# A change to a kernel

A Trainium2 kernel in Tile. Each change is traced through the code before it is run; then its result is given, and at the end why.

## The inputs

From the reference program:

~~~python
D_MODEL = 1024
BATCH = 1
SEQ = 1024
DEPTH = 1
GRID_W = 64
CTX_LEN = 256
D_MIX = D_MODEL
D_ATTN = D_MIX // 2
D_CONV = D_MIX - D_ATTN
HEAD_DIM = 64
N_HEADS = D_ATTN // HEAD_DIM
WIN_H = 8
WIN_W = 16
CONV_K = 3
ROPE_THETA = 10000.0
RMS_EPS = 1e-6
SPLIT_POINTS = (D_ATTN, 2 * D_ATTN, 3 * D_ATTN, 4 * D_ATTN,
                4 * D_ATTN + D_CONV, 4 * D_ATTN + 2 * D_CONV, 4 * D_ATTN + 3 * D_CONV)
D_IN = 4 * D_ATTN + 4 * D_CONV
kernel_name = "hybrid_natten_shortconv_dit_block"
_drawn_inputs = setup_inputs
def setup_inputs(seed: int = 0) -> dict:
    key = jax.random.key(seed)
    ks = jax.random.split(key, 14)
    f32 = jnp.float32
    x = jax.random.normal(ks[0], (BATCH, SEQ, D_MODEL), f32)
    c = jax.random.normal(ks[1], (BATCH, D_MODEL), f32)
    ctx = jax.random.normal(ks[2], (BATCH, CTX_LEN, D_MODEL), f32)
    c_ctx = jax.random.normal(ks[3], (D_MODEL,), f32)
    w_ada = jax.random.normal(ks[4], (DEPTH, D_MODEL, 3 * D_MODEL), f32) * (0.5 * D_MODEL ** -0.5)
    b_ada = jax.random.normal(ks[5], (DEPTH, 3 * D_MODEL), f32) * 0.01
    norm_g = 1.0 + 0.1 * jax.random.normal(ks[6], (DEPTH, D_MODEL), f32)
    w_in = jax.random.normal(ks[7], (DEPTH, D_MODEL, D_IN), f32) * D_MODEL ** -0.5
    q_norm_g = 1.0 + 0.1 * jax.random.normal(ks[8], (DEPTH, HEAD_DIM), f32)
    k_norm_g = 1.0 + 0.1 * jax.random.normal(ks[9], (DEPTH, HEAD_DIM), f32)
    rpb = 0.1 * jax.random.normal(ks[10], (DEPTH, N_HEADS, 2 * WIN_H - 1, 2 * WIN_W - 1), f32)
    conv_w = jax.random.normal(ks[11], (DEPTH, CONV_K, D_CONV), f32) * CONV_K ** -0.5
    conv_b = 0.01 * jax.random.normal(ks[12], (DEPTH, D_CONV), f32)
    w_out = jax.random.normal(ks[13], (DEPTH, D_MIX, D_MODEL), f32) * D_MIX ** -0.5
    return {"x": x, "c": c, "ctx": ctx, "c_ctx": c_ctx, "w_ada": w_ada, "b_ada": b_ada,
            "norm_g": norm_g, "w_in": w_in, "q_norm_g": q_norm_g, "k_norm_g": k_norm_g,
            "rpb": rpb, "conv_w": conv_w, "conv_b": conv_b, "w_out": w_out}
def setup_inputs(seed=0):
    import zlib
    import numpy as np
    out = dict(_drawn_inputs(seed))
    spreads = {}
    factors = {'ctx': 6.223,
     'b_ada': 7.052,
     'q_norm_g': 8.0,
     'k_norm_g': 8.0,
     'rpb': 50.423,
     'conv_b': 36.693}
    for name, (base, spread) in spreads.items():
        noise = np.random.default_rng([zlib.crc32(name.encode()), seed]).standard_normal(out[name].shape)
        drawn = base * np.exp(spread * noise) if base else spread * noise
        out[name] = __import__('jax').numpy.asarray(drawn.astype(out[name].dtype))
    for name, factor in factors.items():
        out[name] = (out[name] * factor).astype(out[name].dtype)
    return out
~~~

## The kernel

This version passes the check below. Parts that the changes do not touch are left out, as marked.

~~~python
from contextlib import ExitStack
import numpy as np
import concourse.bacc as bacc
import concourse.bass as bass
import concourse.tile as tile
from concourse import mybir
from concourse.bass_utils import run_bass_kernel_spmd
F32 = mybir.dt.float32
F32R = mybir.dt.float32r
BF16 = mybir.dt.bfloat16
AF = mybir.ActivationFunctionType
ALU = mybir.AluOpType
AX = mybir.AxisListType
PSUM = bass.MemoryType.PSUM
DRAM = bass.MemoryType.DRAM
P = 128
D = 1024
T = 1024
L = 256
KT = D // P
GW, GH = 64, 16
NB = 8
NH, HD = 8, 64
NPAIR = NH // 2
# ... lines 25 to 31 stand in the diff
    nc = tc.nc
    strict = []
    class ordered:
        def __init__(self, engine):
            self.engine, self.last = engine, None
        def __getattr__(self, name):
            emit = getattr(self.engine, name)
            if self not in strict or name == "dma_start" and self is not sp:
# ... lines 40 to 48 left out
    sp = ordered(nc.sync)
    def sbuf(name, side=None, bufs=1):
# ... lines 51 to 56 left out
        pe.matmul(ps, ah, bl, start=False, stop=False)
        pe.matmul(ps, al, bh, start=False, stop=last)
        return i
    chunk_anchor = []
    def behind(ins, anchor):
        tc.add_manual_dep(ins.ins, anchor.ins.name,
                          mybir.DependencyInfo(mybir.DependencyClass.NoSync, mybir.DependencyReason.DATA),
                          reason="filler")
# ... lines 65 to 72 stand in the diff
    g_d = dr.tile([1, D], F32, name="g_d")
    rope_d = dr.tile([P, 2048], F32, name="rope_d")
    rs_d = many("rs_d", NPAIR, [2, 2, 512])
    z_d = many("z_d", NPAIR, [P, T])
    q_d = many("q_d", NPAIR, [P, 2, 4, 2, 256])
    k_d = many("k_d", NPAIR, [P, 4, 2, 256])
    v_d = many("v_d", NPAIR, [P, 2, 2, NB + 2, HD + 1])
    kc_d = many("kc_d", NPAIR, [P, 2, L])
    ri_d = many("ri_d", NPAIR, [2, T])
    cp = es.enter_context(sbuf("cp"))
    ci = cp.tile([P, P + 2], F32, name="ci")
    ident = ci[:, 0:P]
    vec = cp.tile([P, P], F32, name="vec")
    nvec = vecs.shape[0]
    sp.dma_start(vec[:nvec], vecs)
    sp.dma_start(ci, cst[:, 0:P + 2])
# ... lines 89 to 93 left out
    act.copy(oner[:, 0:1], few[:, 4:5])
# ... lines 95 to 106 left out
    def place(k, shape, dtype, name):
        return hpool.tile(shape, dtype, name=name, tag=f"h{k}")
    def more_h(ks):
        for k in ks:
            t = place(k, [P, 2, T], F32R, f"h{k}")
            hh.append(t[:, 0])
            hl.append(t[:, 1])
# ... lines 114 to 120 left out
    def chunk_load(col, k):
        raw = wpp.tile([P, 3, P], F32, name="wr", tag="wr", bufs=5)
# ... lines 123 to 125 left out
    def chunk_split(raw):
        raw = raw[:].rearrange("p a b -> p (a b)")
# ... lines 128 to 140 left out
    def by_head(v):
        return v.rearrange("p (h d) -> p h d", d=HD)
    def halves(dst, lo, src):
        act.copy(dst, src)
        dve.tensor_tensor(lo, src, dst.bitcast(F32), ALU.subtract)
    vss = []
    def next_vs():
        vss.append(vss.pop(0))
# ... lines 149 to 151 left out
    def put_v(vs, i, ps):
        halves(vs[:, :, 0, i, :HD], vs[:, :, 1, i, :HD], ps.rearrange("p (s d) -> p s d", s=2))
    def normed(qn, ps, scale, n):
        for h in range(n):
            cols = slice(h * HD, (h + 1) * HD)
            act.activation(qn[:, cols], ps[:, cols], AF.Identity, scale=scale[:, h:h + 1])
    stores = []
    def spill(dst, src):
        stores.append(lambda: sp.dma_start(dst, src.bitcast(F32)))
# ... lines 161 to 164 left out
    def rotated(pp, rope, qn, t):
        rot = pp.tile([P, 256], F32, name="rot", tag="rot", bufs=3)
        tmp = pp.tile([P, 256], F32, name="rtmp", tag="rtmp", bufs=1)
        for i, to in enumerate((rot, tmp)):
            dve.tensor_tensor(to[:].rearrange("p (k h d) -> p k h d", k=2, h=2),
                              qn[:].rearrange("p (k h d) -> p k h d", k=2, h=2),
                              rope[:, i, t].rearrange("p k (o d) -> p k o d", o=1).broadcast_to([P, 2, 2, HD]),
                              ALU.mult)
        r4, t4 = (v[:].rearrange("p (h f i) -> p h f i", h=8, f=2) for v in (rot, tmp))
        for f in range(2):
            dve.tensor_tensor(r4[:, :, f], r4[:, :, f], t4[:, :, 1 - f], ALU.add)
        return qn, rot
    def turn_qk(pp, p, two, t0):
        pA = psm.tile([P, 2, 2, P], F32, name="trA", tag="C", bufs=2)
        pB = psm.tile([P, 512], F32, name="trB", tag="C", bufs=2)
        for i, (qn, rot) in enumerate(two):
            pe.transpose(pA[:, 0, i], rot[:, 0:P], ident)
            pe.transpose(pA[:, 1, i], qn[:, 0:P], ident)
# ... lines 183 to 189 stand in the diff
                spill(q_d[p][:, l, t0 // 2], qs[:, l])
            spill(k_d[p][:, t0 // 2], ks)
        return put
    def ctx_products(ch):
        acc = [psm.tile([P, 512], F32, name="cacc", tag="U", bufs=2) for _ in range(2)]
# ... lines 195 to 202 left out
    def ctx_sums(pp, acc):
        for a in acc:
            other = pp.tile([P, 256], F32, name="rtmp", tag="rtmp")
            act.copy(other, a[:, 256:])
            dve.tensor_tensor(a[:, :256], a[:, :256], other, ALU.add)
    def normed_ctx(pp, acc, scales):
        two, vs = [], next_vs()
        for i in range(2):
            qn = pp.tile([P, P], F32, name="kn", tag="kn", bufs=2)
            normed(qn, acc[i], scales[i], 2)
            pool.tensor_tensor(by_head(qn[:]), by_head(qn[:]), gkc.broadcast_to([P, 2, HD]), ALU.mult)
            put_v(vs, i, acc[i][:, P:256])
            two.append(qn)
        return two, vs
    def turn_kc(pp, p, two, vs):
        pB = psm.tile([P, 512], F32, name="trC", tag="C", bufs=2)
        for i in range(2):
            pe.transpose(pB[:, i * P:(i + 1) * P], two[i], ident)
        def put():
            ks = pp.tile([P, 2, 256], F32R, name="ks", tag="ks", bufs=2)
            halves(ks[:, 0], ks[:, 1], pB[:, :256])
            spill(kc_d[p], ks)
            spill_v(p, NB, vs)
        return put
    def proj_tile(ch, t):
        ps = bank("pacc", "OOSS"[t % 4])
# ... lines 229 to 232 left out
    def unit_load(col):
        raws = []
        for q in range(2):
            raws.append(uw.tile([P, 4, P], F32, name="uraw", tag="uraw", bufs=2))
# ... lines 237 to 249 left out
    def do_dves(most=99):
        for queue in chores:
            while queue and not queue[0][0] and (queue is soon or most > 0 and not soon):
                on_dve = queue.pop(0)[1]
# ... lines 254 to 256 left out
    def unit_split(raw, dst):
        got = {}
        def on_act():
            got["h"] = uw.tile([P, 4, P], F32R, name="uh", tag="uh", bufs=4)
            act.copy(got["h"], raw)
        def on_dve():
            wh, wl = got["h"], uw.tile([P, 4, P], F32R, name="ul", tag="ul", bufs=4)
            dve.tensor_tensor(wl, raw, wh[:].bitcast(F32), ALU.subtract)
# ... lines 265 to 269 left out
    def unit(col):
        w = ahead.pop(col, None)
        if w is None:
            w = []
            for r in loaded.pop(col, None) or unit_load(col):
                unit_split(r, w)
        nxt = follows.get(col)
        for half in range(2):
            cols = slice(half * 512, (half + 1) * 512)
            for k in range(KT):
# ... lines 280 to 288 left out
                    if nxt and tick == 0:
                        raws = unit_load(nxt)
                    if nxt and tick in (3, 5):
                        unit_split(raws[tick // 5], ahead.setdefault(nxt, []))
# ... lines 293 to 305 stand in the diff
        return CZA + f * P if f < 4 else CZC + (f - 4) * P
    def conv_group(i, done=None):
        cu = cvp.tile([P, T + 2], F32, name="cu", tag="cu", bufs=1)
        pool.memset(cu[:, 0:1], 0.0)
        pool.memset(cu[:, T + 1:T + 2], 0.0)
        ub = {}
        def keep(half, ps):
            ub[half] = cvp.tile([P, 512], F32, name="ub", tag="ub", bufs=2)
# ... lines 314 to 320 stand in the diff
            for half in range(2):
                chore(lambda half=half: keep(half, done[CU][half]), multiplied(half, done[CCG][half]))
                yield "stage"
        else:
# ... lines 325 to 336 left out
        def tap(n, half):
            return cu[:, n:n + T].rearrange("p (r c) -> p r c", r=16)[:, :, 32 * half:32 * half + 32]
        cvs = []
        def taps(half, n):
            def middle():
                cvs.append(cvp.tile([P, 512], F32, name="cv", tag="cv", bufs=2))
                v = cvs[half][:].rearrange("p (r c) -> p r c", r=16)
                act.activation(v, tap(1, half), AF.Identity, bias=cb[:, i:i + 1], scale=cw[:, 4 + i:5 + i])
            def outer():
                v = cvs[half][:].rearrange("p (r c) -> p r c", r=16)
                dve.scalar_tensor_tensor(v, tap(n, half), cw[:, 4 * n + i:4 * n + i + 1], v, ALU.mult, ALU.add)
            chore(middle if n == 0 else None, outer, slow)
        work = [(half, n) for half in range(2) for n in (0, 2)]
        if done:
            while work:
                taps(*work.pop(0))
        def times(half, v, last):
            dve.tensor_tensor(by_row(cvs[half][:]), blocked(v), by_row(cvs[half][:]), ALU.mult)
            if last:
                sp.dma_start(y_d[4 + i][:, half * 512:(half + 1) * 512], cvs[half])
        def gains():
# ... lines 358 to 365 stand in the diff
                    half, ps = got
                    chore(None, lambda half=half, ps=ps: times(half, ps, True), slow, half)
                else:
                    yield
            yield "stage"
        def gates():
            z, zs = [], []
            for got in unit(z_col(4 + i)):
                if got:
                    z.append(got)
                else:
                    yield
                    if work:
                        taps(*work.pop(0))
            chore(lambda: zs.extend(silus(z)))
            for half in range(2):
                chore(None, lambda half=half: times(half, zs[half][:], done), slow)
            yield "stage"
        for part in (gains, gates) if done else (gates, gains):
            yield from part()
    held = []
    def silus(z):
        out = []
        for half, ps in z:
            out.append(cvp.tile([P, 512], F32, name="zs", tag="ub", bufs=2))
            act.activation(out[half], ps, AF.Silu)
        while held:
            for v in held.pop():
                act.activation(v, v, AF.Silu)
        return out
    def attn_group(f):
        def keep(half, ps):
            z = cvp.tile([P, 512], F32, name="z", tag="ub", bufs=2)
            act.copy(z, ps)
            sp.dma_start(z_d[f][:, half * 512:(half + 1) * 512], z)
# ... lines 401 to 405 left out
    def recip(p, pl):
        ri = pl.tile([P, 16], F32, name="ri", tag="ri", bufs=4)
# ... lines 408 to 426 left out
    xx, slabs, highs, lows, chunks, mods, pts = {}, {}, {}, {}, {}, {}, {}
# ... lines 428 to 431 left out
    def load_slab(m, j):
        new = place(6 + j, [P, KT, 256], F32, "slab") if m == 0 else sl.tile([P, KT, 256], F32, name="slab", tag="slab", bufs=3)
        n = 2 if m == 0 else 1
        for i in range(n):
            rows = slice(KT // n * i, KT // n * (i + 1))
# ... lines 437 to 454 left out
    for u, half in (0, 0), (2, 0), (0, 1), (2, 1), (1, 0), (1, 1):
# ... lines 456 to 462 left out
    pv = tr()
# ... lines 464 to 484 left out
    def cast_slab(m, j, part, cast):
        if part == 0:
            highs[j] = hcp.tile([P, KT, 256], F32R, name="slabh", tag="AB"[j])
            lows[j] = place(6 + j, [P, KT, 256], F32R, "slabl")
        rows = slice(4 * part, 4 * part + 4)
        cast(highs[j][:, rows], slabs[m, j][:, rows])
    def rest_of(m, j, part):
        rows = slice(4 * part, 4 * part + 4)
        dve.tensor_tensor(lows[j][:, rows], slabs[m, j][:, rows], highs[j][:, rows].bitcast(F32), ALU.subtract)
    def split(m, j, part):
        cast_slab(m, j, part, act.copy)
        rest_of(m, j, part)
    def products(m, j, kts=range(KT), parts=(0, 1)):
        if m not in mods:
            mods[m] = tr()
        rows = mods[m][:4 if m else 2, 256 * j:256 * j + 256]
        split_ = [(c4, highs[j]), (c4, lows[j])] if (m, j) >= (1, 1) else [(c0 if m else c2, slabs[m, j])]
        for i, (c, part) in enumerate(split_):
            for kt in kts if i in parts else ():
                pe.matmul(rows, c[:, kt], part[:, kt], start=(i == 0 and kt == 0 and j == 0),
                          stop=(i == len(split_) - 1 and kt == KT - 1 and j == 1), skip_group_check=True)
    def row_copy(m):
        n = 4 if m else 2
        rw = cvp.tile([4, 512], F32, name="rw", tag="ub", bufs=2)
        (act.copy if m else dve.tensor_copy)(rw[:n], mods[m][:n])
        return rw[:n]
    def modulation(m, rw):
        n, ks = 4 if m else 2, slice(2 * m, 2 * m + 2)
        pm = mods[m]
        for j in range(2):
            for i in range(2):
                pe.transpose(pm[:, n * (2 * j + i):n * (2 * j + i + 1)], rw[:, 256 * j + i * P:256 * j + (i + 1) * P],
                             ident[:n, :n])
        both = lambda v: v[:, ks].rearrange("p (k o) -> p k o", o=1).broadcast_to([P, 2, 2])
        abk = ab[:, ks].rearrange("p k (w j) -> p j k w", w=2)
        pm = pm[:, 0:4 * n].rearrange("p (j k w) -> p j k w", j=2, k=2)
        dve.tensor_tensor(abk[:, 0], pm[:, 0, :, 0:2], both(bsh), ALU.add)
        dve.tensor_tensor(abk[:, 1], pm[:, 1, :, 0:2], both(b1), ALU.add)
        if n > 2:
            for j in range(2):
                dve.tensor_tensor(abk[:, j], abk[:, j], pm[:, j, :, 2:4], ALU.add)
        dve.tensor_tensor(abk[:, 1], abk[:, 1], both(ng), ALU.mult)
    def modulated(hi, lo, ps, k, w, on, between=None):
        n = len(ps.shape) > 2 and 512 or 256
        sh, sc = (ab[:, k, 2 * w + j:2 * w + j + 1] for j in range(2))
# ... lines 530 to 536 stand in the diff
        else:
            dve.tensor_scalar(hv, ps, sc, sh, ALU.mult, ALU.add)
        if between:
# ... lines 540 to 546 stand in the diff
        for i in ts:
# ... lines 548 to 554 stand in the diff
            for i in range(2):
                k = 2 * k2 + kk
                pe.transpose(pts[k2][:, (2 * kk + i) * P:(2 * kk + i + 1) * P], xc[:, i, k * P:(k + 1) * P], ident)
    def turn_ctx(k2):
        if k2 % 2 == 0:
            hc.append(hcp.tile([P, KT // 2, 2, L], F32R, name="hc", tag="AB"[k2 // 2]))
        for kk in range(2):
            k = 2 * k2 + kk
# ... lines 563 to 569 stand in the diff
                uc = slice(u * P, (u + 1) * P)
                pe.matmul(acc0[u][half], (wl if i == 1 else wh)[:, uc], l_ if i == 2 else h_,
                          start=k == 0 and i == 0, stop=k == KT - 1 and i == 2)
    def gains_load():
        rw = sl.tile([P, 2048], F32, name="rw8", tag="slab", bufs=3)
        gqk = rw[:, 1024:1152].rearrange("p (n d) -> p n d", n=2)
        for n, g in enumerate((q_g, k_g)):
            sp.dma_start(gqk[:, n], g.broadcast_to([P, HD]))
        sp.dma_start(rw[:, 0:1024], cst[:, P + 2:P + 1026])
        return rw, gqk
    def gains(tables):
        rw, gqk = tables
        pool.tensor_scalar(gqk[:, 0], gqk[:, 0], 0.125, None, ALU.mult)
        gkc1 = cp.tile([P, 1, HD], F32, name="gkc")
        pool.tensor_tensor(gkc1[:, 0], gqk[:, 0], gqk[:, 1], ALU.mult)
        rg = sl.tile([P, 2, NB, 2, HD], F32, name="rg", tag="slab", bufs=3)
        for n in range(2):
            rraw = rw[:, 512 * n:512 * n + 512].rearrange("p (b d) -> p b d", d=HD)
            for k in range(2):
                pool.tensor_tensor(rg[:, n, :, k], rraw, gqk[:, k:k + 1].broadcast_to([P, NB, HD]), ALU.mult)
# ... lines 590 to 603 stand in the diff
    products(0, 0)
    products(0, 1)
    square(xx[0], 0)
    root(0)
# ... lines 608 to 638 left out
    cast_slab(1, 1, 0, act.copy)
# ... lines 640 to 669 left out
    for m in range(1, 4):
# ... lines 671 to 726 left out
        if m == 2:
            ch.append(chunk_load(CQ, 4))
            ch[0:4] = map(chunk_split, ch[0:4])
            ch += [chunk_load(CQ, k) for k in (5, 6, 7)]
        if last:
            group0 = conv_group(0, {u: acc0[n] for n, u in enumerate((CU, CBG, CCG))})
# ... lines 733 to 757 left out
    pss = s_banks.enter_context(psum("pss"))
    def bank(name, tag):
        return (pss if tag == "S" else psm).tile([P, 512], F32, name=name, tag=tag, bufs=2)
    uw = hs.enter_context(sbuf("uw", side="right"))
# ... lines 762 to 775 stand in the diff
        def __init__(self):
            self.acc = cvp.tile([P, D], F32, name="gacc", tag="cu", bufs=1)
            pool.memset(self.acc, 0.0)
            sp.dma_start(self.acc[0:1], b_ada[0:1, 2 * D:3 * D])
            self.w = {}
        def load(self, kt):
            at, tag = ((bmp, "kc_s"), (uw, "uraw"))[kt % 2]
            self.w[kt] = [at.tile([P, 512], F32, name="gs", tag=tag, bufs=2) for _ in range(2)]
            for nh in range(2):
                sp.dma_start(self.w[kt][nh], w_ada[0, kt * P:(kt + 1) * P, 2 * D + nh * 512:2 * D + (nh + 1) * 512])
        def add(self, kt):
            for nh, w in enumerate(self.w.pop(kt)):
                ga = self.acc[:, nh * 512:(nh + 1) * 512]
                dve.scalar_tensor_tensor(ga, w, c2[:, kt, 0:1], ga, ALU.mult, ALU.add)
        def split(self):
            self.parts = []
            for nh, tag in enumerate(("cv", "ub")):
                two = [cvp.tile([P, 512], F32R, name="gp", tag=tag, bufs=2) for _ in range(2)]
                halves(*two, self.acc[:, nh * 512:(nh + 1) * 512])
                self.parts.append(two)
        def sum(self):
            for nh in range(2):
                ps = psm.tile([P, 512], F32, name="pgate", tag="U", bufs=2)
                for i, part in enumerate(self.parts[nh]):
                    pe.matmul(ps[0:1], ones, part, start=(i == 0), stop=(i == 1))
                gr = cvp.tile([P, 512], F32, name="gr", tag="cv", bufs=2)
                act.copy(gr[0:1], ps[0:1])
                stores.append(lambda nh=nh, gr=gr: sp.dma_start(g_d[:, nh * 512:(nh + 1) * 512], gr[0:1]))
    def twice(rows):
        n = 1
# ... lines 806 to 811 stand in the diff
            self.cps, self.po = {}, {}
        def place(self):
            return prp if self.h % 2 else hcp
        def load_k(self):
            h = self.h
            self.k = self.place().tile([P, 4, 2, 256], F32R, name="k_s", tag="A")
            sp.dma_start(self.k[:].bitcast(F32).rearrange("p t l c -> p (t l c)"), twice(k_d[self.p][64 * self.s:64 * self.s + 64]))
        def load_q(self):
            h = self.h
            self.q = self.place().tile([P, 2, T], F32R, name="q_s", tag="B")
            self.kc = bmp.tile([P, 2, L], F32R, name="kc_s", tag="kc_s", bufs=2)
            for k in range(2):
                sp.dma_start(self.q[:, k].bitcast(F32).rearrange("p (t c) -> p t c", c=256),
                             q_d[self.p][64 * self.s:64 * self.s + 64, :, :, k].rearrange("d l t c -> (d l) t c"))
            sp.dma_start(self.kc[:].bitcast(F32).rearrange("p l c -> p (l c)"), twice(kc_d[self.p][64 * self.s:64 * self.s + 64]))
        def load_v(self):
            h = self.h
            self.v = vts[h % 2]
            for l in range(2):
                sp.dma_start(self.v[:, l].bitcast(F32), v_d[self.p][:, self.s, l])
        def masks(self):
            self.bt = bmp.tile([P, 3, 384], F32, name="bt", tag="bt", bufs=2)
            sp.dma_start(self.bt[:].rearrange("p v n -> p (v n)"), t4_d[self.h])
        def ctx_scores(self, g):
            pc = psm.tile([P, 2, 256], F32, name="pc", tag="C", bufs=2)
            q = self.q[:, 1, g * 256:(g + 1) * 256]
            for i in range(2):
# ... lines 839 to 885 stand in the diff
            return lambda: dve.tensor_tensor(pl, sc, ph[:].bitcast(F32), ALU.subtract)
# ... lines 887 to 924 stand in the diff
            heads[o // 4].ctx_out(o % 4)
# ... lines 926 to 951 stand in the diff
            next(fill, None)
        done = []
        if o >= 0:
# ... lines 955 to 982 stand in the diff
        for _ in range(ticks - (n > 0)):
            next(fill, None)
        for hd_, bank_ in done:
            hd_.finish(bank_)
        do_acts()
    heads = [head(h) for h in range(NH)]
    sbs, exps, ready, lat_rest = {}, {}, [], []
# ... lines 990 to 1001 left out
    sq = pp.tile([P, 4, HD + 1], F32, name="sq")
    vss += [pp.tile([P, 2, 2, 2, HD + 1], F32R, name=f"vs{i}")[:] for i in range(3)]
    for v in vss:
        for l in range(2):
            pool.memset(v[:, :, l, :, HD:HD + 1].bitcast(F32), 1.0 - l)
    pool.memset(sq[:, :, HD:], EPS)
    rope = pp.tile([P, 2, NB, 2, HD], F32, name="rope")
    sp.dma_start(rope[:].rearrange("p a b k d -> p (a b k d)"), rope_d)
    gate, tables = gate_row(), masked_tables()
    tiles, scales, waiting, nxt, raws = {}, {}, [], [], []
    NT = NPAIR * NB
    def flush():
        while stores:
            stores.pop(0)()
    for n in range(NT + 3):
        p, t = divmod(n, NB)
        at = 2 if p < NPAIR - 1 else 0
        if 1 <= t and p + 1 < NPAIR:
            raws += [chunk_load(CQ + (p + 1) * P, k) for k in ([t - 1] if t < NB - 1 else [t - 1, t])]
# ... lines 1021 to 1069 left out
        while waiting:
            waiting.pop(0)()
# ... lines 1072 to 1075 left out
        if t == at + 2 and n < NT:
            kc = normed_ctx(pp, cacc, cscales)
# ... lines 1078 to 1089 left out
        if n % 2 == 0 and n >= 4:
            waiting.append(turn_qk(pp, (n - 4) // NB, [tiles.pop(n - 4), tiles.pop(n - 3)], (n - 4) % NB))
        if t == at + 3 and n < NT:
            waiting.append(turn_kc(pp, p, *kc))
    while waiting:
        waiting.pop(0)()
# ... lines 1096 to 1101 left out
    vts = [prp.tile([P, 2, NB + 2, HD + 1], F32R, name=f"v{i}") for i in range(2)]
    fill_up(prp, 64)
    gating = []
    def gated(f):
        ri = ap.tile([P, 16], F32, name="ri", tag="ri", bufs=4)
        sp.dma_start(ri, rs_d[f].rearrange("h b (x c) -> (h b x) c", c=16))
        cols = [slice(half * 512, (half + 1) * 512) for half in range(2)]
        zs = [ap.tile([P, 512], F32, name="zs", tag="zs", bufs=2) for _ in cols]
        for v, c in zip(zs, cols):
            sp.dma_start(v, z_d[f][:, c])
        yield
        dve.reciprocal(ri, ri)
        sp.dma_start(ri_d[f].rearrange("h (x c) -> (h x) c", c=16), ri)
        held.append(zs)
# ... lines 1116 to 1120 left out
        for v, c in zip(zs, cols):
            tb, rb = (ap.tile([P, 512], F32, name=n, tag=n, bufs=1) for n in ("tb", "rb"))
            half = cols.index(c)
            sp.dma_start(tb, o_d[f][:, c])
            load_sums(f, half, rb, sp)
            yield
            dve.tensor_tensor(v, v, rb, ALU.mult)
            dve.tensor_tensor(tb, tb, v, ALU.mult)
            sp.dma_start(y_d[f][:, c], tb)
            yield
    with sbuf("att") as ap, psum("psb") as psb:
        sbank = psb.tile([P, 2, 512], F32, name="pss")
        strict[:] = every
        mx = ap.tile([P, T], F32, name="mx")
# ... lines 1135 to 1141 stand in the diff
            if h + 1 < NH and g:
                nx = heads[h + 1]
                for load in ((nx.masks, nx.load_q), (nx.load_k,), ())[g - 1]:
                    load()
            quarter(n)
            if ready:
                p = ready.pop()
                if p < NPAIR - 1:
                    gating.append(gated(p))
                else:
                    recip(p, ap)
        for step in gating:
            for _ in step:
# ... lines 1155 to 1169 left out
    def load_wo(wp, nh, f):
        raw = op.tile([P, 512], F32, name="woraw", tag="woraw", bufs=4)
        act.dma_start(raw, w_out[0, f * P:(f + 1) * P, nh * 512:(nh + 1) * 512])
        if nh:
            dve.tensor_tensor(raw, raw, gate[:, 512:], ALU.mult)
        wh = wp.tile([P, 512], F32R, name=f"woh{nh}{f}")
        wl = wp.tile([P, 512], F32R, name=f"wol{nh}{f}")
        act.copy(wh, raw)
        dve.tensor_tensor(wl, raw, wh[:].bitcast(F32), ALU.subtract)
        wo[nh, f] = wh, wl
    def put_y(yp, f):
        yh = yp.tile([P, T], F32R, name=f"yh{f}")
        yl = yp.tile([P, T], F32R, name=f"yl{f}")
        for half in range(2):
            cols = slice(half * 512, (half + 1) * 512)
# ... lines 1185 to 1198 left out
            dve.tensor_tensor(natural(yl[:], half), tv, natural(yh[:].bitcast(F32), half), ALU.subtract)
# ... lines 1200 to 1208 left out
    sp.dma_start(gate, g_d.broadcast_to([P, D]))
    def out_mm(ps, nh, t, f, c=slice(0, 512)):
        rows = slice(t * P, (t + 1) * P)
        mm3(ps[:, c], y[f][0][:, rows], y[f][1][:, rows], *(w[:, c] for w in wo[nh, f]), f == FORDER[0], f == FORDER[-1])
    def out_tile(ps, nh, t, pieces=(slice(0, 512),)):
        rows, cols = slice(t * P, (t + 1) * P), slice(nh * 512, (nh + 1) * 512)
        xr = rp.tile([P, 512], F32, name="xr", tag="xr", bufs=3)
        sp.dma_start(xr, x[0, rows, cols])
        ot = rp.tile([P, 512], F32, name="ot", tag="ot", bufs=3)
        if nh:
            for c in pieces:
                part = slice(c.start + 512, c.stop + 512)
                dve.tensor_tensor(ot[:, c], ps[c.start][:, c], xr[:, c], ALU.add)
                sp.dma_start(out[0, rows, part], ot[:, c])
        else:
            dve.tensor_tensor(ot, ps, gate[:, cols], ALU.mult)
            pool.tensor_tensor(ot, ot, xr, ALU.add)
            sp.dma_start(out[0, rows, cols], ot)
    first = {t: bank("pout", "SCO"[t // 2]) for t in range(6)}
# ... lines 1228 to 1234 left out
    for n, (nh, t) in enumerate([(0, 6), (0, 7)] + [(1, t) for t in range(NB)]):
        pieces = [slice(0, 384), slice(384, 512)] if (nh, t) == (1, NB - 1) else [slice(0, 512)]
        ps = {c.start: bank("pout", "USC"[(n + i) % 2 + i]) for i, c in enumerate(pieces)}
        for c in pieces:
            for f in FORDER:
                out_mm(ps[c.start], nh, t, f, c)
        out_tile(ps if nh else ps[0], nh, t, pieces)
def constants():
# ... lines 1243 to 1266 stand in the diff
def kernel(**inputs):
# ... lines 1268 to 1275 stand in the diff
    arrays["vecs"] = np.concatenate([np.asarray(v).reshape(-1, P) for v in vecs])
    arrays["cst"] = constants()
    aps = [nc.dram_tensor(f"in_{n}", a.shape, mybir.dt.from_np(a.dtype), kind="ExternalInput").ap()
           for n, a in arrays.items()]
    out = nc.dram_tensor("out", (1, T, D), F32, kind="ExternalOutput").ap()
# ... lines 1281 to 1284 left out
~~~

## The check

Each version is built for the chip and then run in the instruction-level simulator with its race detector on. The run must end, and the outputs must be finite and agree with the reference within bounds. A version can fail by a data race, a semaphore race, a deadlock, NaN or inf, wrong values, a read of memory that it has not written, or a refusal by the build. The simulator fills memory that was never written with NaN and refuses most reads of bytes that still belong to an earlier tile. Tile gives a tile its slot at its first write; tiles of one tag take their slots in the order in which the code first writes them, while other ready work may be reordered; a deadlock over slots is found when the kernel is built. The race detector takes semaphore waits and drains, with what follows from them, as order. Queue order serves between TensorE's matmuls and transposes, except in the row-tile case below; on another engine it does not order a compute instruction's write after an earlier compute instruction's read, whatever the distance. It also counts as data races, when nothing orders them, two engines on one PSUM bank and 32-partition quadrant, reads included; two matmuls from different row tiles of one tiling mode into one bank and quadrant; and two Pool instructions in which different Q7 cores both read or both write the same 16 partitions, the cores being counted from each operand's start partition. A wait on an engine's compute instruction covers its earlier compute instructions. Most reads of SBUF or PSUM bytes last written under another tensor's name are refused, padding included.

## Change 1, to the kernel above

~~~diff
--- before.py
+++ after.py
@@ -25,7 +25,7 @@
 NEG = -1.0e30
 CTXT = 3
 FORDER = [4, 5, 6, 0, 1, 2, 3, 7]
-TICKS = [2, 3, 3, 3, 3, 2, 3, 3, 2] + 2 * (8 * [3] + 2 * [4]) + 3 * [3] + [4, 4, 3, 2]
+TICKS = [2, 3, 3, 3, 3, 2, 3, 3, 2] + 2 * (8 * [3] + 2 * [4]) + 3 * [3] + [4, 5, 4]
 EPS = 1e-6
 CQ, CK, CV, CZA, CU, CBG, CCG, CZC = (512 * i for i in range(8))
 def body(tc, es, x, ctxt, w_ada, b_ada, w_in, q_g, k_g, rpbr, w_out, vecs, cst, out):
@@ -65,8 +65,8 @@
     dr = es.enter_context(tc.tile_pool(name="dr", bufs=1, space=DRAM))
     def many(name, n, shape):
         return [dr.tile(shape, F32, name=f"{name}{i}")[:] for i in range(n)]
-    t2_d = dr.tile([8, NH * 31, 24], F32, name="t2_d")
-    t3_d = dr.tile([NH, 16, 8, 384], F32, name="t3_d")
+    t2_d = dr.tile([8, NH * 47, 16], F32, name="t2_d")
+    t3_d = dr.tile([NH, 8, 16, 512], F32, name="t3_d")
     t4_d = many("t4_d", NH, [P, 3 * 384])
     o_d = many("o_d", NPAIR, [P, T])
     y_d = many("y_d", KT, [P, T])
@@ -183,7 +183,8 @@
             pe.transpose(pB[:, i * P:(i + 1) * P], rot[:, P:256], ident)
         def put():
             qs = pp.tile([P, 2, 2, 256], F32R, name="qs", tag="qs", bufs=2)
-            halves(qs[:, 0], qs[:, 1], pA[:].rearrange("p k i d -> p k (i d)"))
+            halves(*(qs[:, l].rearrange("p k (c r) -> p k c r", r=16) for l in range(2)),
+                   pA[:].rearrange("p k i d -> p k (i d)").rearrange("p k (r c) -> p k c r", r=16))
             ks = pp.tile([P, 2, 256], F32R, name="ks", tag="ks", bufs=2)
             halves(ks[:, 0], ks[:, 1], pB[:, :256])
             for l in range(2):
@@ -293,13 +294,13 @@
                 mm3(ps, *w[k], hh[k][:, cols], hl[k][:, cols], k == 0, k == KT - 1)
             yield half, ps
     def blocked(v):
-        return v.rearrange("p (b r c) -> p b r c", b=4, r=16)
+        return v.rearrange("p (b r c) -> p b r c", b=2, r=16)
     def by_row(v):
-        return v.rearrange("p (r b c) -> p b r c", r=16, b=4)
+        return v.rearrange("p (r b c) -> p b r c", r=16, b=2)
     def natural(v, half):
-        return v.rearrange("p (r b c) -> p b r c", r=16, b=8)[:, 4 * half:4 * half + 4]
+        return v.rearrange("p (r b c) -> p b r c", r=16, b=4)[:, 2 * half:2 * half + 2]
     def blocked8(v):
-        return v.rearrange("p (b r c) -> p b r c", b=8, r=8)
+        return v.rearrange("p (b r c) -> p b r c", b=4, r=8)
     def rows8(v, half, b):
         return v.rearrange("p (r b c) -> p b r c", r=16, b=b)[:, :, 8 * half:8 * half + 8]
     def z_col(f):
@@ -314,7 +315,7 @@
             act.copy(ub[half], ps)
         def multiplied(half, ps):
             def product():
-                to, of = (rows8(cu[:, 1:T + 1], half, 8), blocked8) if done else (natural(cu[:, 1:T + 1], half), blocked)
+                to, of = (rows8(cu[:, 1:T + 1], half, 4), blocked8) if done else (natural(cu[:, 1:T + 1], half), blocked)
                 dve.tensor_tensor(to, of(ps[:]), of(ub[half][:]), ALU.mult)
             return product
         if done:
@@ -358,8 +359,8 @@
             for half, ps in sorted(done[CBG].items()) if done else ():
                 for q in range(2):
                     def gain(half=half, ps=ps, q=q):
-                        v = rows8(cvs[q][:], half, 4)
-                        dve.tensor_tensor(v, blocked8(ps[:])[:, 4 * q:4 * q + 4], v, ALU.mult)
+                        v = rows8(cvs[q][:], half, 2)
+                        dve.tensor_tensor(v, blocked8(ps[:])[:, 2 * q:2 * q + 2], v, ALU.mult)
                     chore(None, gain, slow)
             for got in unit(CBG + i * P) if not done else ():
                 if got:
@@ -530,7 +531,7 @@
         hw = bmp.tile([P, 512], F32, name="hw", tag="kc_s", bufs=2)
         hv = hw[:, :n]
         if n == 512:
-            hv = hv.rearrange("p (r b c) -> p r b c", r=8, b=8)
+            hv = hv.rearrange("p (r b c) -> p r b c", r=8, b=4)
         act.activation(hi, ps, AF.Identity, bias=sh, scale=sc)
         if on is act:
             act.activation(hv, ps, AF.Identity, bias=sh, scale=sc)
@@ -540,7 +541,7 @@
             between()
         dve.tensor_tensor(lo, hv, hi.bitcast(F32), ALU.subtract)
     def rows_of(v, half):
-        return v.rearrange("p (b r c) -> p r b c", b=8, r=16)[:, 8 * half:8 * half + 8]
+        return v.rearrange("p (b r c) -> p r b c", b=4, r=16)[:, 8 * half:8 * half + 8]
     def transposed(half, k, ts=range(4)):
         if (half, k) not in pts:
             pts[half, k] = tr()
@@ -548,7 +549,7 @@
             pe.transpose(pts[half, k][:, i * P:(i + 1) * P], xx[4 * half + i][:, k * P:(k + 1) * P], ident)
     def turn(half, k, on, between=None):
         modulated(rows_of(hh[k], half), rows_of(hl[k], half),
-                  pts.pop((half, k))[:].rearrange("p (r b c) -> p r b c", r=8, b=8), k, 0, on, between)
+                  pts.pop((half, k))[:].rearrange("p (r b c) -> p r b c", r=8, b=4), k, 0, on, between)
     def transposed_ctx(k2):
         pts[k2] = tr()
         for kk in range(2):
@@ -563,7 +564,7 @@
             modulated(hc[k // 4][:, k % 4, 0], hc[k // 4][:, k % 4, 1], pts[k2][:, kk * 256:(kk + 1) * 256], k, 1, (act, dve)[kk])
     def first_columns(half, k, part=range(3)):
         wh, wl = chunks[k][:2]
-        h_, l_ = (v.rearrange("p (b r c) -> p b (r c)", b=8, r=16)[:, :, 64 * half:64 * half + 64]
+        h_, l_ = (v.rearrange("p (b r c) -> p b (r c)", b=4, r=16)[:, :, 128 * half:128 * half + 128]
                   for v in (hh[k], hl[k]))
         for i in part:
             for u in (0, 2, 1):
@@ -590,14 +591,14 @@
         sp.dma_start(rope_d, rg[:].rearrange("p n b k d -> p (n b k d)"))
         return gkc1[:]
     def bias_tables():
-        for kc in range(8):
-            sp.dma_start(t2_d[kc], bass.AP(rpbr.tensor, rpbr.offset + 7 - kc, [[31, NH * 31], [1, 24]]))
+        for kr in range(8):
+            sp.dma_start(t2_d[kr], bass.AP(rpbr.tensor, rpbr.offset + 7 - kr, [[23, NH * 47], [1, 16]]))
         t2 = t2_d[:]
-        for kr in range(16):
-            if kr % 4 == 0:
+        for kc in range(16):
+            if kc % 4 == 0:
                 yield
-            sp.dma_start(t3_d[:, kr], bass.AP(t2.tensor, t2.offset + (15 - kr) * 24,
-                                              [[744, NH], [NH * 744, 8], [1, 384]]))
+            sp.dma_start(t3_d[:, :, kc], bass.AP(t2.tensor, t2.offset + (15 - kc) * 16,
+                                                 [[752, NH], [NH * 752, 8], [1, 512]]))
     def split_chunk(k):
         chunks[k] = chunk_split(chunks[k])
     more_h(range(6))
@@ -762,14 +763,17 @@
     def masked_tables():
         mk, bt = (bmp.tile([P, 3, 384], F32, name=n, tag="bt", bufs=2) for n in ("mk", "btw"))
         sp.dma_start(mk[:].rearrange("p v n -> p (v n)"), cst[:, P + 1026:P + 1026 + 1152])
-        view = lambda t, n: t.rearrange("p (o r c) -> p o r c", r=16, c=8)
+        flat = lambda v: v[:].rearrange("p v n -> p (v n)")[:, :1128].rearrange("p (a c r) -> p a c r", a=2, r=12)
+        mk = flat(mk)
         for h in range(NH):
             raw = bmp.tile([P, 512], F32, name="braw", tag="kc_s", bufs=2)
-            sp.dma_start(raw[:, :384], t3_d[h].rearrange("a b c -> (a b) c"))
+            sp.dma_start(raw, t3_d[h].rearrange("a b c -> (a b) c"))
             yield
-            for n in range(3):
-                dve.tensor_tensor(view(bt[:, n], n), raw[:, :384].rearrange("p (r o c) -> p o r c", r=16, c=8),
-                                  view(mk[:, n], n), ALU.add)
+            by_col = raw[:].rearrange("p (c r) -> p c r", r=16)
+            for a in range(2):
+                rows = slice(4 - 4 * a, 16 - 4 * a)
+                for to, of in ((slice(0, 31), slice(0, 31)), (slice(31, 47), slice(7, 23))):
+                    dve.tensor_tensor(flat(bt)[:, a, to], by_col[:, of, rows], mk[:, a, to], ALU.add)
             stores.append(lambda h=h: sp.dma_start(t4_d[h], bt[:].rearrange("p v n -> p (v n)")))
             yield
     class gate_row:
@@ -806,6 +810,15 @@
         for step, size in list(rows.ap)[1:]:
             n *= size
         return bass.AP(rows.tensor, rows.offset, [[n, HD], [0, 2], [1, n]])
+    def span(j):
+        return max(j // 2 * 16 - 7, 0), min(j // 2 * 16 + 24, GW)
+    def seen(v, j, cols=None):
+        lo, hi = cols or span(j)
+        return v.rearrange("p (c r) -> p c r", r=16)[:, lo:hi, 4 * (j % 2):4 * (j % 2) + 12]
+    def cells(v, j, cols=None):
+        at = span(j)
+        lo, hi = cols or at
+        return v[:, (lo - at[0]) * 12:(hi - at[0]) * 12].rearrange("p (c r) -> p c r", r=12)
     class head:
         def __init__(self, h):
             self.h, self.p, self.s = h, h // 2, h % 2
@@ -839,47 +852,42 @@
                 for l in range(2):
                     pe.matmul(pc[:, i], self.kc[:, l, i * P:(i + 1) * P], q,
                               start=(i == 0 and l == 0), stop=(i == 1 and l == 1), skip_group_check=True)
-            sc = ap.tile([P, 2, 256], F32, name="sc", tag="sc", bufs=3)
+            sc = ap.tile([P, 2, 256], F32, name="sc", tag="sc", bufs=4)
             act.copy(sc, pc)
             self.cps[g] = sc, pc
         def ctx_max(self, g):
             sc, pc = self.cps[g]
             dve.tensor_tensor(mx[:, g * 256:(g + 1) * 256], pc[:, 0], sc[:, 1], ALU.max)
             self.cps[g] = sc
-        def span(self, j):
-            return max(j - 1, 0), min(j + 1, NB - 1)
         def scores(self, j, ps):
-            lo, hi = self.span(j)
-            n = (hi - lo + 1) * P
-            q = self.q[:, 0, lo * P:(hi + 1) * P]
+            q = seen(self.q[:, 0], j)
             for l in range(2):
-                pe.matmul(ps[:, :n], self.k[:, j // 2, l, j % 2 * P:(j % 2 + 1) * P], q, start=(l == 0), stop=(l == 1))
+                pe.matmul(cells(ps, j), self.k[:, j // 2, l, j % 2 * P:(j % 2 + 1) * P], q, start=(l == 0), stop=(l == 1))
         def lat_max(self, j, sb):
-            lo, hi = self.span(j)
-            m = mx[:, lo * P:(hi + 1) * P]
-            dve.tensor_tensor(m, m, sb[:, :(hi - lo + 1) * P], ALU.max)
+            m = seen(mx[:], j)
+            dve.tensor_tensor(m, m, cells(sb, j), ALU.max)
         def pv(self, bank, cols, j, ph, pl, last):
             first = bank not in self.po
             if first:
                 self.po[bank] = psm.tile([P, 512], F32, name="po", tag="O", bufs=2)
-            o_ = self.po[bank][0:HD + 1, cols]
+            o_ = cols(self.po[bank][0:HD + 1])
             vh, vl = self.v[:, 0, j], self.v[:, 1, j]
             pe.matmul(o_, vh, ph, start=first, stop=False, skip_group_check=True)
             pe.matmul(o_, vl, ph, start=False, stop=False, skip_group_check=True)
             pe.matmul(o_, vh, pl, start=False, stop=last, skip_group_check=True)
         def lat_out(self, j, ph, pl):
-            lo, hi = max(j - 1, 0), min(j + 1, NB - 1)
-            for a, b in ((lo, min(hi, 3)), (max(lo, 4), hi)):
-                if a <= b:
-                    src = slice((a - lo) * P, (b + 1 - lo) * P)
-                    self.pv(a // 4, slice((a % 4) * P, (b % 4 + 1) * P), j,
-                            ph[:, src], pl[:, src], (a // 4, j) in ((0, 4), (1, 7)))
+            lo, hi = span(j)
+            for bank in range(2):
+                at = max(lo, 32 * bank), min(hi, 32 * bank + 32)
+                if at[0] < at[1]:
+                    self.pv(bank, lambda o: seen(o, j, (at[0] - 32 * bank, at[1] - 32 * bank)), j,
+                            cells(ph, j, at), cells(pl, j, at), (bank, j) in ((0, 5), (1, 7)))
         def ctx_exp(self, g):
             sc = self.cps[g]
             m = mg[:, g * 256:(g + 1) * 256].rearrange("p (o q) -> p o q", o=1)
             dve.tensor_tensor(sc, sc, m.broadcast_to([P, 2, 256]), ALU.subtract)
-            ph = ap.tile([P, 2, 256], F32R, name="phc", tag="phc", bufs=2)
-            pl = ap.tile([P, 2, 256], F32R, name="plc", tag="plc", bufs=2)
+            ph = ap.tile([P, 2, 256], F32R, name="phc", tag="phc", bufs=1)
+            pl = ap.tile([P, 2, 256], F32R, name="plc", tag="plc", bufs=1)
             act.activation(ph, sc, AF.Exp)
             act.activation(sc, sc, AF.Exp)
             self.cps[g] = ph, pl
@@ -887,38 +895,37 @@
         def ctx_out(self, g):
             ph, pl = self.cps.pop(g)
             for i in range(2):
-                self.pv(g // 2, slice((g % 2) * 256, (g % 2 + 1) * 256), NB + i, ph[:, i], pl[:, i], False)
+                self.pv(g // 2, lambda o: o[:, (g % 2) * 256:(g % 2 + 1) * 256], NB + i, ph[:, i], pl[:, i], False)
         def finish(self, bank):
             ob = ap.tile([P, 512], F32, name="ob", tag="ob", bufs=1)
-            act.copy(ob[0:HD + 1], self.po[bank][0:HD + 1])
+            act.copy(blocked(ob[0:HD + 1]), self.po[bank][0:HD + 1].rearrange("p (b c r) -> p b r c", b=2, r=16))
             act.dma_start(rs_d[self.p][self.s, bank:bank + 1], ob[64:65])
             act.dma_start(o_d[self.p][64 * self.s:64 * self.s + 64, bank * 512:(bank + 1) * 512], ob[0:64])
     def pair_of(n):
         h, g = divmod(n, 4)
-        two = [(h, 0), (h - 1, 7)] if g == 0 else [(h, 2 * g - 1), (h, 2 * g)]
-        return [(i, heads[h_], j) for i, (h_, j) in enumerate(two) if 0 <= h_ < NH]
-    def both(v, n, pair):
-        w = 256 if n % 4 == 0 else 384
-        return v[:, pair[0][0]:pair[-1][0] + 1, :w]
-    def maxima_of(n, pair):
-        step, w = (768, 256) if n % 4 == 0 else (P, 384)
-        lo = (2 * (n % 4) - 2) * P if n % 4 else pair[0][0] * step
-        v = mg[:, lo:lo + w].rearrange("p (o c) -> p o c", o=1)
-        if len(pair) == 1:
-            return v
-        part = list(v.ap)
-        return bass.AP(v.tensor, v.offset, [part[0], [step, 2], [1, w]])
+        return [(a, heads[h], 2 * g + a) for a in range(2)] if 0 <= h < NH else []
+    def both(v, n, part=slice(0, 31)):
+        lo, hi = span(2 * (n % 4))
+        return v[:, :, part.start * 12:min(part.stop, hi - lo) * 12]
+    def maxima_of(n):
+        lo, hi = span(2 * (n % 4))
+        v = mg[:]
+        return bass.AP(v.tensor, v.offset + lo * 16, [list(v.ap)[0], [4, 2], [16, hi - lo], [1, 12]])
+    def turned(n):
+        g = n % 4
+        return [b for b, there in (((2 * g + 2) % NB, n + 1 < 4 * NH), (2 * g + 1, n >= 0)) if there][::-1 if g < 3 else 1]
     def quarter(n):
         live = lambda m: 0 <= m < 4 * NH
         ticks = TICKS[n]
         e, o = n - 2, n - 3
-        if live(e):
-            hd, g = heads[e // 4], e % 4
+        blocks = turned(e) if -1 <= e < 4 * NH else []
+        nb = len(blocks)
+        if blocks:
             pm = psm.tile([P, 512], F32, name="pmx", tag="C", bufs=2)
-            for i in range(2):
-                pe.transpose(pm[:, i * P:(i + 1) * P], mx[:, (2 * g + i) * P:(2 * g + i + 1) * P], ident)
+            for i, b in enumerate(blocks):
+                pe.transpose(pm[:, i * P:(i + 1) * P], mx[:, b * P:(b + 1) * P], ident)
             rm = ap.tile([P, 2], F32, name="rm", tag="rm", bufs=8)
-            dve.tensor_reduce(rm, pm[:, :256].rearrange("p (i k) -> p i k", i=2), AX.X, ALU.max)
+            dve.tensor_reduce(rm[:, :nb], pm[:, :nb * P].rearrange("p (i k) -> p i k", i=nb), AX.X, ALU.max)
         while lat_rest:
             lat_rest.pop()()
         if live(o):
@@ -926,26 +933,29 @@
         do_dves(3)
         if gating and next(gating[0], "end"):
             gating.pop(0)
-        if live(e):
-            for i in range(2):
+        if blocks:
+            for i in range(nb):
                 pe.transpose(pm[:, 256 + i * P:256 + (i + 1) * P], rm[:, i:i + 1].broadcast_to([P, P]), ident)
-            act.copy(mg[:, g * 256:(g + 1) * 256], pm[:, 256:512])
+            v, step = mg[:, blocks[0] * P:], (blocks[-1] - blocks[0]) * P or P
+            act.copy(bass.AP(v.tensor, v.offset, [list(v.ap)[0], [step, nb], [1, P]]),
+                     pm[:, 256:256 + nb * P].rearrange("p (i k) -> p i k", i=nb))
         now = pair_of(n)
         for i, hd_, j in now:
             hd_.scores(j, sbank[:, i])
         if n == 0:
             next(fill)
             ticks -= 1
-        if live(n):
-            heads[n // 4].ctx_scores(n % 4)
+        ctx_now = [m for m in ([0, 1] if n == 0 else [n + 1]) if live(m)]
+        for m in ctx_now:
+            heads[m // 4].ctx_scores(m % 4)
         if live(e):
-            ctx_rest = hd.ctx_exp(g)
-        if e in sbs or e in exps:
-            pair, sb = pair_of(e), sbs.pop(e)
-            w = both(sb, e, pair)
-            dve.tensor_tensor(w, w, maxima_of(e, pair), ALU.subtract)
+            ctx_rest = heads[e // 4].ctx_exp(e % 4)
+            sb = sbs.pop(e)
+            w = both(sb, e)
+            w4 = w.rearrange("p a (c r) -> p a c r", r=12)
+            dve.tensor_tensor(w4, w4, maxima_of(e), ALU.subtract)
             exps[e] = [ap.tile([P, 2, 384], F32R, name=m, tag=m, bufs=2) for m in ("phl", "pll")]
-            ph, pl = (both(v, e, pair) for v in exps[e])
+            ph, pl = (both(v, e) for v in exps[e])
             act.activation(ph, w, AF.Exp)
             act.activation(w, w, AF.Exp)
         for _ in range(n > 0):
@@ -955,28 +965,22 @@
             pho, plo = exps.pop(o)
             for i, hd_, j in pair_of(o):
                 hd_.lat_out(j, pho[:, i], plo[:, i])
-                if j in (4, 7):
+                if j in (5, 7):
                     done.append((hd_, j // 7))
                     if j == 7 and hd_.s:
                         ready.append(hd_.p)
         if now:
             sb = sbs[n] = sb_new()
-            g_ = n % 4
-            if g_:
-                bt = now[0][1].bt
-                bias = bt[:, 1:2].broadcast_to([P, 2, 384]) if g_ == 2 else bt[:, 0:2] if g_ == 1 else bt[:, 1:3]
-                dve.tensor_tensor(sb, sbank[:, :, :384], bias, ALU.add)
-            else:
-                for i, hd_, j in now:
-                    cols = slice(P, 384) if j == 0 else slice(0, 256)
-                    dve.tensor_tensor(sb[:, i, :256], sbank[:, i, :256], hd_.bt[:, 1, cols], ALU.add)
-            if live(n):
-                heads[n // 4].ctx_max(n % 4)
+            bt = now[0][1].bt[:].rearrange("p v n -> p (v n)")[:, :1128].rearrange("p (a n) -> p a n", a=2)
+            for at, slot, w_ in (((0, 31, 8), (8, 15, 16)), ((0, 0, 31),), ((0, 0, 31),), ((0, 0, 15), (15, 39, 8)))[n % 4]:
+                dve.tensor_tensor(sb[:, :, at * 12:(at + w_) * 12], sbank[:, :, at * 12:(at + w_) * 12],
+                                  bt[:, :, slot * 12:(slot + w_) * 12], ALU.add)
+            for m in ctx_now:
+                heads[m // 4].ctx_max(m % 4)
             for i, hd_, j in now:
                 hd_.lat_max(j, sb[:, i])
         if live(e):
             ctx_rest()
-        if e in sbs or e in exps:
             lat_rest.append(lambda: dve.tensor_tensor(pl, w, ph.bitcast(F32), ALU.subtract))
             if n + 1 >= len(TICKS) or TICKS[n + 1] == 2:
                 lat_rest.pop()()
@@ -1135,7 +1139,7 @@
         sb_new = lambda: ap.tile([P, 2, 384], F32, name="sb", tag="sb", bufs=3)
         mg = ap.tile([P, T], F32, name="mg")
         heads[0].load_v()
-        for n in range(4 * NH + 4):
+        for n in range(len(TICKS)):
             h, g = divmod(n, 4)
             if 0 < h < NH and g == 0:
                 heads[h].load_v()
@@ -1243,24 +1247,22 @@
     p = np.arange(P)
     nf = HD // 4
     inv = np.power(10000.0, -np.arange(nf, dtype=np.float64) / nf).astype(np.float32)
-    row = (p // 8).astype(np.float32)[:, None, None] + np.zeros((1, NB, 1), np.float32)
-    col = (p % 8).astype(np.float32)[:, None, None] + 8.0 * np.arange(NB, dtype=np.float32)[None, :, None]
+    at = np.arange(NB)[None, :, None]
+    row = ((p // 16)[:, None, None] + 8 * (at % 2)).astype(np.float32)
+    col = ((p % 16)[:, None, None] + 16 * (at // 2)).astype(np.float32)
     ang = np.stack([row * inv, col * inv], axis=2).astype(np.float32)
     cos, sin = (f(ang.astype(np.float64)).astype(np.float32) for f in (np.cos, np.sin))
     cos = np.stack([cos, cos], axis=3)
     sin = np.stack([sin, -sin], axis=3)
-    kr, kc = (p // 8)[:, None, None], (p % 8)[:, None, None]
-    qr, q = np.arange(16)[None, :, None], (np.arange(24) - 8)[None, None, :]
-    start = np.clip(qr - 4, 0, GH - 8)
-    rowok = (kr >= start) & (kr < start + 8)
-    colok = (kc - q >= -8) & (kc - q < 8)
-    m_int = np.where(rowok & colok, np.float32(0), np.float32(NEG))
-    m_row = np.where(rowok, np.float32(0), np.float32(NEG))[:, :, 0]
+    kr, kc = (v[:, None, None, None] for v in (p // 16, p % 16))
+    a, i = np.arange(2)[None, :, None, None], np.arange(12)[None, None, None, :]
+    q = np.concatenate([np.arange(31) - 7, np.arange(16)])[None, None, :, None]
+    start = np.clip(4 * a + i - 4, 0, GH - 8)
+    rowok = (kr + 8 * a >= start) & (kr + 8 * a < start + 8)
+    colok = (kc - q >= -8) & (kc - q < 8) | (np.arange(47) >= 31)[None, None, :, None]
     comb = np.eye(2)[p % 2]
-    by_block = m_int.reshape(P, 16, 3, 8).transpose(0, 2, 1, 3)
-    mk = np.stack([by_block] * 3, axis=1)
-    mk[:, 0, 0] = m_row[:, :, None]
-    mk[:, 2, 2] = m_row[:, :, None]
+    mk = np.zeros((P, 1152), np.float32)
+    mk[:, :1128] = np.where(rowok & colok, np.float32(0), np.float32(NEG)).reshape(P, 1128)
     parts = [np.eye(P), comb, cos, sin, mk]
     return np.concatenate([a.reshape(P, -1).astype(np.float32) for a in parts], axis=1)
 _INS = ["x", "ctx", "w_ada", "b_ada", "w_in", "q_norm_g", "k_norm_g", "rpb", "w_out"]
@@ -1268,8 +1270,8 @@
     nc = bacc.Bacc("TRN2", target_bir_lowering=False, num_devices=1)
     arrays = {n: np.ascontiguousarray(inputs[n]) for n in _INS}
     rpb = arrays["rpb"][0]
-    padded = np.zeros((NH, 31, 31), rpb.dtype)
-    padded[:, 8:23] = rpb[:, ::-1, ::-1]
+    padded = np.zeros((NH, 47, 23), rpb.dtype)
+    padded[:, 7:38, 4:19] = rpb[:, ::-1, ::-1].transpose(0, 2, 1)
     arrays["rpb"] = padded
     vecs = [inputs["c"], inputs["c_ctx"], inputs["norm_g"], inputs["b_ada"][0, :2 * D],
             inputs["conv_w"], inputs["conv_b"]]
~~~

### Trace

1. The hunks, in order.
- `TICKS`: 35 entries; the tick sum is kept (tail 13 before and after).
- `t2_d` becomes [8,376,16], `t3_d` [8,8,16,512]; `t4_d` stays [P,1152].
- `put`: `qs` is written in (c r) order.
- `blocked`, `by_row`, `natural`, `blocked8`, `multiplied`, `gain`, `hv`, `rows_of`, `turn`, `first_columns`: the block count is halved (16-column blocks).
- `bias_tables`: new DRAM patterns.
- `masked_tables`: `raw` is loaded 512 wide; `bt` ("btw", tag "bt") is written through `flat`, columns 0:1128.
- New `span`, `seen`, `cells`; tag "sc" gets 4 slots.
- `scores`, `lat_max`, `pv`, `lat_out`: strided views of `self.q`, `mx`, `po` (tag "O").
- "phc" and "plc" get 1 slot; `finish` reorders while copying.
- `pair_of`, `both`, `maxima_of`, `turned`, `quarter`: new schedule for `pm`/`pc` (tag "C"), `mx`, `mg`; context scores run one quarter earlier.
- Loop bound `len(TICKS)`; constants and `padded` [8,47,23].

2. Do the DRAM patterns stay in bounds? For `t2_d[kr]` the highest index is 7 + 23·375 + 15 = 8647, and `padded` holds 8·47·23 = 8648. For `t3_d` it is 240 + 752·7 + 6016·7 + 511 = 48127, against 8·376·16 = 48128. Both end on the last element. The generator still yields four times.

3. Does the bias index match? The row index is 7−kr+r into a reversed band at 4:19, so key row minus query row is 4+kr−r. For a=0, r=4+i gives kr−i. For a=1, r=i gives kr+4−i, which is (kr+8)−(4+i). The column index is 15−kc+c into a band at 7:38, which gives kc−(c−7), matching `q = arange(31) - 7`. Slots 31..46 take c=7..22, that is q=0..15, with no column mask. Values agree.

4. Who writes `btw` before the store reads it? The tile is `[P, 3, 384]`, 1152 columns. The only writes are `dve.tensor_tensor(flat(bt)[:, a, to], ...)`, with `flat` cut at `[:, :1128]` as a=2, c=47, r=12. a=0 fills columns 0..563 (to 0:31 and 31:47), a=1 fills 564..1127. The store is unchanged: `sp.dma_start(t4_d[h], bt[:].rearrange("p v n -> p (v n)"))`, 1152 columns. The removed loop `for n in range(3)` wrote three times 384 columns, the whole tile. Now columns 1128..1151, bytes 4512..4607 of every partition, have no writer under the name "btw". `mk` is a different tile in the other slot of the tag, and its zero padding comes from `cst` and covers `mk` only. No memset of `bt` appears in `masked_tables`. The store for h=0 therefore reads 24 unwritten columns on 128 partitions. What used these bytes earlier depends on pool lines that are left out. If another tensor wrote them, the read is refused, padding included. If nothing did, it is a read of memory never written, which the check also lists as a failure. This holds on every schedule, during the projection loop when `flush` runs the stores.

5. Are those columns consumed later? `masks` loads all 1152 into `self.bt`, and `quarter` cuts `[:, :1128]`, with highest slot 39+8 = 47. So the tail reaches no arithmetic; the fault is the DMA read alone.

6. Does the bias add read only written `sbank` and `sb`? g=0: `span(0)` = (0,24), adds cover 0..8 (slot 31, edge mask) and 8..24 (slot 15, q=8). g=1: (9,40) and g=2: (25,56), 31 columns, 372 ≤ 384, slot 0 is q=−7. g=3: (41,64), 23 columns, adds 0..15 and 15..23 (slot 39, q=8, column 56). `both` stops at `min(31, hi-lo)*12`. Reads equal writes on every trip.

7. Is `mx` written before it is read? A block of 128 is 8 grid columns. n=0: `ctx_max` 0 and 1 write blocks 0..3, `lat_max` touches 0..2. n=1: `ctx_max(2)` writes 4,5, then `lat_max` touches 1..4. n=2: `ctx_max(3)` writes 6,7, `lat_max` touches 3..6. The transposes: e=−1 (n=1) takes block 0, whose columns only j=0,1 see; e=0 takes [1,2] after j=2,3; e=1 takes [3,4]; e=2 takes [5,6] at n=4, after j=6,7 at n=3; e=3 takes [0,7] at n=5, after the next head's j=0,1 at n=4; e=31 takes [7]. The next head overwrites blocks 0,1 at n=3, 2,3 at n=4, 4,5 at n=5 and 6,7 at n=6, each after the last transpose of those blocks (n=2, 3, 4, 5). Order holds.

8. Is `mg` complete for each use? e=0 needs blocks 0..2, written at n=1 and n=2. e=1 needs 1..4. e=3 needs 5..7, and its copy uses step 896 from block 0, ending at 1023; overwriting block 0 disturbs nothing still needed. `maxima_of(3)` reaches 656 + 4 + 16·22 + 11 = 1023, inside the tile.

9. Can slots deadlock? Tag "C" has 2: n=0 has no `pm` (e=−2) and two `pc`, both released by `ctx_max` in that quarter; later quarters hold one `pm` and one `pc`. Tag "sc": tile m is written at n=m−1 and last read by `ctx_rest` at n=m+2, so four are live, which equals `bufs=4`. "phc"/"plc": written at n=e+2 and read by `ctx_out(o % 4)` at n=e+3, which stands before `ctx_exp` in `quarter`, so one slot serves. Tag "O": bank 0 finishes at j=5, bank 1 at j=7, and the next head takes them at g=0 and g=1. Space changes by +2 KiB −4 KiB. `ctx_scores` for the next head at g=3 follows `nx.load_q` at g=1. No cycle appears.

10. Does `po` accumulate correctly? The Trainium skill, "PSUM — Partial Sum Buffer", states that a first matmul clears the bank's written-bits, that later ones add where set and overwrite where clear, and that a strided output marks only its own columns. Bank 0 starts with `ctx_out(0)`, bank 1 with j=2 (columns 32..39), each with `start=first` once. `ctx_out` 0..3 cover all 512 columns of both banks before `finish`. The last lattice write to bank 0 is j=5 (span 25..56), to bank 1 j=7. n=34 gives o=31, so the last head finishes.

11. Are the new operands legal? The DVE and ACT patterns have at most three free dimensions and one PSUM input each. The matmuls of `scores` and `lat_out` have float32r moving operands and PSUM outputs of at most 372 columns, within one bank. On strided float32r operands the Trainium skill does not say, so a refusal rests on nothing printed.

12. Weighing. Bounds, indices, slots and PSUM bits close in steps 2, 3 and 6 to 10. The one fault shown by the printed lines is step 4: the `t4_d[h]` store reads 1152 columns of `btw`, of which 1128 are written. It is certain on every schedule and comes before attention starts. A pass needs the simulator to let an unwritten tail be copied by DMA unremarked. The forecast is a refused read of unwritten or foreign memory.

Verdict before the run: it reads memory that it has not written, or goes out of bounds (chance of passing: 27 in 100).

### Result

The version read memory that it had not written, or went out of bounds.

~~~text
RuntimeError: Attempt to read data for sbuf tensor btw_1615 (id: 230) accessed memory that's partially uninitialized
~~~

## Trying a fix

Step 4 found this. The message's `btw_1615` is the tile named "btw", and "partially uninitialized" fits columns 1128..1151, which `flat` never writes. The `t4_d[h]` store has to stop at 1128, and the load in `masks` with it, or it would read unwritten DRAM.

~~~diff
--- before.py
+++ after.py
@@ -775,5 +775,5 @@
                 for to, of in ((slice(0, 31), slice(0, 31)), (slice(31, 47), slice(7, 23))):
                     dve.tensor_tensor(flat(bt)[:, a, to], by_col[:, of, rows], mk[:, a, to], ALU.add)
-            stores.append(lambda h=h: sp.dma_start(t4_d[h], bt[:].rearrange("p v n -> p (v n)")))
+            stores.append(lambda h=h: sp.dma_start(t4_d[h][:, :1128], bt[:].rearrange("p v n -> p (v n)")[:, :1128]))
             yield
     class gate_row:
@@ -845,5 +845,5 @@
         def masks(self):
             self.bt = bmp.tile([P, 3, 384], F32, name="bt", tag="bt", bufs=2)
-            sp.dma_start(self.bt[:].rearrange("p v n -> p (v n)"), t4_d[self.h])
+            sp.dma_start(self.bt[:].rearrange("p v n -> p (v n)")[:, :1128], t4_d[self.h][:, :1128])
         def ctx_scores(self, g):
             pc = psm.tile([P, 2, 256], F32, name="pc", tag="C", bufs=2)
~~~

Both DMAs now move exactly the 2·47·12 = 1128 columns that `masked_tables` writes and `quarter` slices. No tile, slot or instruction is added, so space stays the same. The first run stopped before attention, so a race or a wrong value in the new `quarter` schedule could still show; steps 6 to 10 found its order and indices sound, which makes a pass likely. Chance of passing: 85 in 100.

The patched version passed the check.

The run confirms that the patched version passes the whole check, the attention phase included; it was not run on a chip. This is a cure: the read of unwritten bytes is gone, and no order is added. The store did not strictly have to stop at 1128: writing columns 1128..1151 of `btw` before it would meet the same rule. It gives up no part of the change. The two hunks were tested only together. `t4_d` keeps rows of 3·384 columns, whose last 24 are now neither written nor read; that is unused space and no fault.

## Why change 1 failed

The rule comes from the check and the message: most reads that cover any unwritten byte, this DMA's included, are refused, whether or not the value is used. Before the change, `for n in range(3)` wrote 3·384 columns, the whole tile, so the same whole-tile store was sound. On the chip side, the code shows that the copied tail would reach no result, so only the checker objects (not run on a chip).

The trace in hindsight. Step 4 decided it, by the real cause. In step 5 the 47 called the highest slot is the exclusive end, and the highest slot is 46. Step 4 left open what had held those bytes, since the pool lines are left out; the message reports partly uninitialized memory. Step 12's doubt, that a DMA might copy the tail unremarked, is settled: the read was refused. Step 11's doubt on strided float32r operands is settled for the build and simulator, because the patched version keeps those matmuls; the chip is not run. The patched version also keeps the schedule of steps 7 to 10, and it passes. The trace named no second fault, and the run showed none.

To carry over. When a change narrows the view through which a tile is filled but keeps the tile's shape, compare the columns written with the columns of every instruction or DMA that reads it, including those the diff leaves untouched. Either the read shrinks to the written columns or the rest is written first.
